# A change to a kernel

A Trainium2 kernel in Tile for eight cores. Each change is traced through the code before it is run; then its result is given, and at the end why.

## The inputs

From the reference program:

~~~python
D_MODEL = 1024
BATCH = 1
SEQ = 512
DEPTH = 2
N_MIXERS = 2
N_Q_HEADS = 16
N_KV_HEADS = 2
HEAD_DIM = 64
QKV_DIM = (N_Q_HEADS + 2 * N_KV_HEADS) * HEAD_DIM
WINDOW = 128
ATTN_BLOCK = 128
N_REL_BUCKETS = 32
REL_MAX_DISTANCE = 128
CONV_DIM = D_MODEL
CONV_WIDTH = 3
N_GROUPS = 4
EXPERTS_PER_GROUP = 8
N_EXPERTS = N_GROUPS * EXPERTS_PER_GROUP
TOP_K_IN_GROUP = 2
EXPERT_FF = 512
MOE_BLOCK = 128
RMS_EPS = 1e-5
N_ATTN_LAYERS = (DEPTH + 1) // 2
N_CONV_LAYERS = DEPTH // 2
kernel_name = "hybrid_swa_shortconv_hmoe"
_drawn_inputs = setup_float32
def setup_float32(seed: int = 0) -> dict:
    key = jax.random.key(0)
    ks = jax.random.split(key, 24)
    f32 = jnp.float32
    nrm = lambda k, shape, s: (jax.random.normal(k, shape, f32) * s)
    D = D_MODEL
    return {
        "x": nrm(ks[0], (BATCH, SEQ, D), 1.0),
        "norm_mix": 1.0 + nrm(ks[1], (DEPTH, D), 0.02),
        "norm_ffn": 1.0 + nrm(ks[2], (DEPTH, D), 0.02),
        "final_norm": 1.0 + nrm(ks[3], (D,), 0.02),
        "rel_bias": nrm(ks[4], (N_REL_BUCKETS, N_Q_HEADS), 0.5),
        "attn_w_qkv": nrm(ks[5], (N_ATTN_LAYERS, D, QKV_DIM), D ** -0.5),
        "attn_b_qkv": nrm(ks[6], (N_ATTN_LAYERS, QKV_DIM), 0.02),
        "attn_w_o": nrm(ks[7], (N_ATTN_LAYERS, N_Q_HEADS * HEAD_DIM, D), (N_Q_HEADS * HEAD_DIM) ** -0.5),
        "attn_b_o": nrm(ks[8], (N_ATTN_LAYERS, D), 0.02),
        "attn_sinks": nrm(ks[9], (N_ATTN_LAYERS, N_Q_HEADS), 1.0),
        "conv_w_in": nrm(ks[10], (N_CONV_LAYERS, D, 3 * CONV_DIM), D ** -0.5),
        "conv_w": nrm(ks[11], (N_CONV_LAYERS, CONV_WIDTH, CONV_DIM), CONV_WIDTH ** -0.5),
        "conv_w_out": nrm(ks[12], (N_CONV_LAYERS, CONV_DIM, D), CONV_DIM ** -0.5),
        "moe_w_group": nrm(ks[13], (DEPTH, D, N_GROUPS), D ** -0.5),
        "moe_b_group": nrm(ks[14], (DEPTH, N_GROUPS), 0.01),
        "moe_w_expert": nrm(ks[15], (DEPTH, D, N_EXPERTS), D ** -0.5),
        "moe_b_expert": nrm(ks[16], (DEPTH, N_EXPERTS), 0.01),
        "moe_w_gate_up": nrm(ks[17], (DEPTH, N_EXPERTS, D, 2 * EXPERT_FF), D ** -0.5),
        "moe_w_down": nrm(ks[18], (DEPTH, N_EXPERTS, EXPERT_FF, D), EXPERT_FF ** -0.5),
    }
def setup_float32(seed=0):
    import zlib
    import numpy as np
    out = dict(_drawn_inputs(seed))
    spreads = {}
    factors = {}
    for name, (base, spread) in spreads.items():
        noise = np.random.default_rng([zlib.crc32(name.encode()), seed]).standard_normal(out[name].shape)
        drawn = base * np.exp(spread * noise) if base else spread * noise
        out[name] = __import__('jax').numpy.asarray(drawn.astype(out[name].dtype))
    for name, factor in factors.items():
        out[name] = (out[name] * factor).astype(out[name].dtype)
    return out
def setup_inputs():
    return {k: jnp.asarray(v).astype(jnp.bfloat16) for k, v in setup_float32(0).items()}
~~~

## The kernel

This version passes the check below. Parts that the changes do not touch are left out, as marked.

~~~python
import numpy as np
import concourse.bass as bass
from concourse import mybir
from concourse.replica_groups import get_cc_xor_peer_info
BF = mybir.dt.bfloat16
HF = mybir.dt.float16
F32 = mybir.dt.float32
ALU = mybir.AluOpType
ACTF = mybir.ActivationFunctionType
AX = mybir.AxisListType
ALL = [list(range(8))]
CAP = 64
EPS = 1e-5
WARM = {"b": 3, "o": 3, "a": 4, "g0": 12, "g1": 12, "s": 3, "h": 3, "z": 4, "xc": 7, "y": 4}
POINTS = {
    "o0": (2, 1), "o1": (0, 1), "x0": (6, 1), "g0": (0, 1), "c00": (5, 1), "c01": (1, 1),
    "xc": (6, 1), "y0": (13, 1), "y1": (0, 1), "x1": (6, 1), "g1": (0, 1), "c10": (0, 0), "c11": (0, 0),
}
def input_shard_spec():
    r = ("core_a", "core_b", "hbm")
    return {
        "conv_w": (None, None, r),
    }
def _bucket_onehot():
    oh = np.zeros((33, 383), np.float32)
    for j in range(383):
        d = 255 - j
        if 0 <= d < 128:
            if d < 16:
                b = d
            else:
                b = 16 + int(np.float32(np.log(np.float32(d) / np.float32(16))) / np.float32(np.log(128 / 16)) * np.float32(16))
                b = min(b, 31)
            oh[b, j] = 1.0
        else:
            oh[32, j] = 1.0
    return oh
def _consts():
    p = np.arange(128)
    ident = np.eye(128)
    j2 = (p[:, None] % 64 == p[None, :] % 64) * 1.0
    u = (p[:, None] < 64) * (p[:, None] < (p[None, :] % 64)) * 1.0
    ones = np.ones((128, 128))
    iota = np.tile(np.repeat(np.arange(64.0), 4)[None, :], (128, 1))
    return np.concatenate([ident, j2, u, ones, iota], axis=1).astype(np.float16), np.concatenate([ident, ident[::-1]], axis=1)
def kernel(tc, ins, outs):
    import ml_dtypes
    nc = tc.nc
    V, A, P, T, G = nc.vector, nc.scalar, nc.sync, nc.tensor, nc.gpsimd
    out = outs[0][0]
    x_in = ins["x"][0]
    ch, cb = _consts()
    cst_d = nc.inline_tensor(ch, name="cst_d")
# ... lines 54 to 56 left out
    with contextlib.ExitStack() as es:
# ... lines 58 to 63 left out
        dp = es.enter_context(tc.tile_pool(name="dp", bufs=1, space=bass.MemoryType.DRAM))
        half = cp.tile([128, 1], F32, name="half")
        V.memset(half[:], -0.5)
        def order(later_, earlier):
            tc.add_manual_dep(
                later_.ins, earlier.ins.name,
                mybir.DependencyInfo(mybir.DependencyClass.NoSync, mybir.DependencyReason.SCHED_ONLY),
                reason="keep this order on the engine")
            return later_
        def rsqrt(o, i):
            ms = sp.tile([128, 1], F32, name="ms")
            V.tensor_scalar(ms[:], i, EPS, None, ALU.add)
            G.tensor_tensor(o, ms[:], half[:], op=ALU.pow)
        def ps(shape=(128, 512), dt=F32):
            return pp.tile(list(shape), dt, name="ps", tag="ps")
        cst = cp.tile([128, 768], HF, name="cst")
        cstb = cp.tile([128, 256], BF, name="cstb")
        rows = cp.tile([37, 128], BF, name="rows")
        rowm = cp.tile([16, 128], BF, name="rowm")
        oh = cp.tile([33, 384], BF, name="oh", tag="oh")
        rb = cp.tile([33, 16], BF, name="rb")
        V.memset(rb[32:33, :], -1e30)
        A.dma_start(out=cstb[:], in_=cstb_d[:])
        warm = cp.tile([128, 1], F32, name="warm")
        A.activation(warm[:], half[:], ACTF.Exp)
        A.dma_start(out=rowm[:], in_=ins["norm_mix"][:, :].rearrange("l (c p) -> (l c) p", p=128))
        G.dma_start(out=rb[0:32, :], in_=ins["rel_bias"][:, :])
        G.dma_start(out=oh[:, 0:383], in_=oh_d[:])
        def warmup(n, rhs, lhs, behind=None):
            pw = ps()
            w = rhs.free_size()
            for _ in range(n):
                mm = T.matmul(pw[:, 0:w], lhs, rhs, start=True, stop=True)
                if behind is not None:
                    order(mm, behind)
        gpid = G.partition_id()
        x = b8.tile([128, 4, 1024], BF, name="x", tag="b8")
# ... lines 101 to 111 left out
        sink = cp.tile([128, 2], BF, name="sink")
        G.dma_start(out=sink[:], in_=ins["attn_sinks"][:, bass.ds(gpid * 2, 2)].partition_broadcast(128))
        wqkv = ins["attn_w_qkv"][0].rearrange("(c p) n -> p c n", p=128)
        wqkv_t = wm.tile([128, 8, 384], BF, name="wqkv_t", tag="qkv")
# ... lines 116 to 121 left out
        def follow(ins_):
            if tail:
                order(ins_, tail[0])
            tail[:] = [ins_]
        def need(n):
            feed(n - nfed[0])
        def feed(n):
            for _ in range(max(0, min(n, len(stream)))):
                if small:
                    small.pop(0)()
                dst, src = stream.pop(0)
                ins_ = P.dma_start(out=dst(), in_=src)
                nfed[0] += 1
                deps = [prev[-4].ins.name] if len(prev) >= 4 else []
                if gate:
                    deps.append(gate.pop().ins.name)
                for d in deps:
                    tc.add_manual_dep(
                        ins_.ins, d,
                        mybir.DependencyInfo(mybir.DependencyClass.Sync, mybir.DependencyReason.DATA),
                        reason="pace the weight stream")
                follow(ins_)
                prev.append(ins_)
        def point(name, inst):
            n, held = POINTS[name]
            feed(n)
            gate[:] = [inst] if held else []
        def lazy(shape, name, tag, pool):
            box = []
            def get():
                if not box:
                    box.append(pool.tile(shape, BF, name=name, tag=tag))
                return box[0]
            return get
        def queue_wide(get, dram):
            src = dram.rearrange("(c p) n -> p c n", p=128)
            for c in range(8):
                stream.append((lambda c=c: get()[:, c, :], src[:, c, :]))
        wo = sp.tile([128, 1024], BF, name="wo", tag="hT", bufs=1)
        stream.append((lambda: wo[:], ins["attn_w_o"][0, bass.ds(pid * 128, 128), :]))
        def queue_experts(l):
            W = [(lazy([128, 8, 1024], "gu", "gu", wp), lazy([128, 4, 1024], "dn", "dn", wp)) for _ in range(4)]
            def gu(e):
                queue_wide(W[e][0], ins["moe_w_gate_up"][l, bass.ds(pid * 4 + e, 1)].rearrange("o k n -> (o k) n"))
            def dn(e, cs):
                dv = ins["moe_w_down"][l, bass.ds(pid * 4 + e, 1)].rearrange("o k n -> (o k) n").rearrange("(c p) n -> p c n", p=128)
                for c in cs:
                    stream.append((lambda c=c: W[e][1]()[:, c, :], dv[:, c, :]))
            def dnq(e, q):
                dv = ins["moe_w_down"][l, bass.ds(pid * 4 + e, 1)].rearrange("o k n -> (o k) n").rearrange("(c p) (f q n) -> p c f q n", p=128, f=2, q=2)
                for f in range(2):
                    stream.append((lambda f=f: W[e][1]()[:].rearrange("p c (f q n) -> p c f q n", f=2, q=2)[:, :, f, q, :], dv[:, :, f, q, :]))
# ... lines 174 to 184 left out
        bv = cp.tile([128, 64], BF, name="bv")
        xo = cp.tile([128, 512], BF, name="xo", tag="scr")
        bo = cp.tile([33, 1024], BF, name="bo")
        wr8 = cp.tile([128, 2, 36], BF, name="wr8")
        bes = []
        def later(o, i):
            small.append(lambda: follow(P.dma_start(out=o, in_=i)))
        ident = cst[:, 0:128]
# ... lines 193 to 196 left out
        identf = cp.tile([128, 128], F32, name="identf")
        jf = cp.tile([128, 128], F32, name="jf")
        ends = {}
        def seq(e, inst):
            if e in ends:
                order(inst, ends[e])
            ends[e] = inst
            return inst
        ssa = cp.tile([128, 4], F32, name="ssa")
        ssb = cp.tile([128, 4], F32, name="ssb")
        rs = cp.tile([128, 4], F32, name="rs")
        junk = cp.tile([128, 512], BF, name="junk")
        junk2 = cp.tile([128, 512], HF, name="junk2")
        wz = cp.tile([128, 512], HF, name="wz", tag="scr2")
# ... lines 211 to 213 left out
        rsb = cp.tile([16, 384], BF, name="rsb")
        G.memset(rsb[:], 0.0)
        ones16 = cp.tile([128, 128], HF, name="ones16", tag="oA")
        G.memset(ones16[:], 1.0)
        gmix = cp.tile([128, 16], F32, name="gmix")
        xnT = b8.tile([128, 8, 512], HF, name="xnT", tag="b8")
        pg_, pr = ps((128, 16), BF), ps()
        for t in range(4):
# ... lines 222 to 225 left out
            for c in range(8):
                mm = seq("T", T.transpose(pts[c // 2][:, c % 2, t * 128:(t + 1) * 128], x[:, t, c * 128:(c + 1) * 128], identb))
            seq("A", A.activation(junk[:, 0:512], x[:, t, 0:512], ACTF.Square, scale=1.0 / 32, accum_out=ssa[:, t:t + 1]))
            seq("V", V.scalar_tensor_tensor(junk2[:], x[:, t, 512:1024], 1.0 / 1024, x[:, t, 512:1024], ALU.mult, ALU.mult, accum_out=ssb[:, t:t + 1]))
            if t == 2:
                seq("V", V.tensor_copy(gmix[:], pg_[:]))
        pq, pk, pv = ps(), ps(), ps((128, 4, 128))
        def evac(c):
            pt = pts[c // 2][:, c % 2, :]
            if c not in (2, 3, 6):
                seq("V", V.tensor_scalar(xnT[:, c, :], pt, gmix[:, c:c + 1], None, ALU.mult))
            else:
                seq("A", A.activation(xnT[:, c, :], pt, ACTF.Copy, scale=gmix[:, c:c + 1]))
        for c in (0, 2, 1, 3):
            evac(c)
        seq("V", V.scalar_tensor_tensor(ssa[:], ssa[:], EPS, ssb[:], ALU.add, ALU.add))
        G.tensor_tensor(rs[:], ssa[:], half[:].to_broadcast([128, 4]), op=ALU.pow)
        seq("V", V.tensor_copy(rsb[:, 0:383], pr[0:16, 0:383]))
        for c in (4, 6, 5, 7):
            evac(c)
        warmup(WARM["b"], wz[:], wz[:, 0:128], behind=mm)
        rd = dp.tile([16, 384], BF, name="rd")
        follow(P.dma_start(out=cst[:, 0:256], in_=cst_d[:, 0:256]))
        feed(3)
        follow(P.dma_start(out=rd[:], in_=rsb[:]))
        feed(3)
        bias = cp.tile([128, 2, 256], BF, name="bias", tag="bias")
        for h in range(2):
            row = rd[bass.ds(pid * 2 + h, 1), :]
            src = bass.AP(tensor=row.tensor, offset=row.offset, ap=[[1, 128], [1, 256]])
            follow(P.dma_start(out=bias[:, h, :], in_=src))
        later(bv[:], bq[:, bass.ds(kvo + 1152, 64)].partition_broadcast(128))
        later(cst[:, 256:768], cst_d[:, 256:768])
        for l in range(2):
            later(wr8[:, l, 0:4], ins["moe_w_group"][l, bass.ds(pid * 128, 128), :])
            later(wr8[:, l, 4:36], ins["moe_w_expert"][l, bass.ds(pid * 128, 128), :])
        for f in range(2):
            fs = slice(f * 64, f * 64 + 64)
            later(xo[fs, :], x_in[bass.ds(pid * 64, 64), f * 512:(f + 1) * 512])
        later(bo[0:1, :], ins["attn_b_o"][:, :])
        later(bo[32:33, :], ins["final_norm"].rearrange("(o n) -> o n", o=1))
        for l in range(2):
            be = cp.tile([128, 36], BF, name=f"be{l}")
            later(be[:, 0:4], ins["moe_b_group"][l:l + 1, :].partition_broadcast(128))
            later(be[:, 4:36], ins["moe_b_expert"][l:l + 1, :].partition_broadcast(128))
            bes.append(be)
        feed(9)
        for i, c in enumerate((0, 2, 1, 3, 4, 6, 5, 7)):
            seq("T", T.matmul(pq[:], wq[:, c, :], xnT[:, c, :], start=(i == 0), stop=(i == 7)))
        dg = cp.tile([128, 4, 128], HF, name="dg", tag="h_b")
        for t in range(4):
            seq("V", V.tensor_scalar(dg[:, t, :], ident, rs[:, t:t + 1], None, ALU.mult))
        pR = ps()
        seq("T", T.matmul(pR[:], ones16[:], dg[:].rearrange("p t n -> p (t n)"), start=True, stop=True))
        rall = cp.tile([128, 512], F32, name="rall", tag="h_a")
        seq("A", A.activation(rall[:], pR[:], ACTF.Copy))
        pt = ps((128, 512), BF)
        seq("T", T.transpose(pt[:, 0:37], rows[:], identb[0:37, 0:37]))
        gcols = cp.tile([128, 38], F32, name="gcols")
        seq("V", V.tensor_copy(gcols[:, 16:37], pt[:, 16:37]))
        seq("V", V.tensor_scalar(gcols[:, 37:38], gcols[:, 35:36], 0.125, None, ALU.mult))
        G.tensor_copy(identf[:], ident)
        G.tensor_copy(jf[:], cst[:, 128:256])
        for c in range(8):
            for d in range(2):
# ... lines 291 to 294 left out
        qT = cp.tile([128, 512], HF, name="qT", tag="qT")
        kT = cp.tile([128, 514], HF, name="kT", tag="kT")
        qs = sp.tile([128, 512], F32, name="qs", tag="y")
        ks_ = sp.tile([128, 512], F32, name="ks", tag="y")
        nsink = cp.tile([128, 2, 2], F32, name="nsink")
        for i in range(2):
            cs = slice(i * 256, i * 256 + 256)
            seq("V", V.scalar_tensor_tensor(qs[:, cs], pq[:, cs], 0.125, rall[:, cs], ALU.mult, ALU.mult))
            seq("A", A.activation(qT[:, cs], qs[:, cs], ACTF.Identity, bias=gcols[:, 37:38]))
        vs = sp.tile([128, 4, 64], F32, name="vs", tag="th")
        for t in range(4):
            seq("A", A.activation(vs[:, t, :], pv[:, t, 0:64], ACTF.Copy, scale=rs[:, t:t + 1]))
        v = cp.tile([128, 4, 65], HF, name="v")
        V.memset(v[:, :, 64:65], 1.0)
# ... lines 309 to 311 left out
            seq("V", V.tensor_tensor(ks_[:, cs], pk[:, cs], rall[:, cs], op=ALU.mult))
            seq("V", V.tensor_scalar(kT[:, cs], ks_[:, cs], gcols[:, 36:37], None, ALU.add))
        seq("V", V.tensor_scalar(nsink[:], sink[:].unsqueeze(2).to_broadcast([128, 2, 2]), -1.0, None, ALU.mult))
# ... lines 315 to 327 left out
        oT = cp.tile([128, 512], HF, name="oT", tag="oT")
        es_ = cp.tile([128, 2, 2, 2], F32, name="es_")
        den = cp.tile([128, 2, 2, 2], F32, name="den")
        pos = [ps((128, 2, 2, 65)) for _ in range(2)]
        pbs = {}
        for pr_ in range(2):
            for h in range(2):
                s = sc[h, pr_]
                nm = sp.tile([128, 2], F32, name="nm", bufs=4)
                if pr_ == 0:
                    seq("V", V.tensor_reduce(nm[:, 0:1], s[:, 0, 128:256], axis=AX.X, op=ALU.max, negate=True))
                    seq("V", V.tensor_reduce(nm[:, 1:2], s[:, 1, :], axis=AX.X, op=ALU.max, negate=True))
                else:
                    seq("V", V.tensor_reduce(nm[:], s[:], axis=AX.X, op=ALU.max, negate=True))
                seq("V", V.tensor_tensor(nm[:], nm[:], nsink[:, h, :], op=ALU.min))
                G.tensor_tensor(es_[:, pr_, h, :], nm[:], nsink[:, h, :], op=ALU.subtract)
                pb = sp.tile([128, 2, 256], HF, name="pb", bufs=4)
# ... lines 345 to 350 left out
        def pv_of(pr_, h, eng):
# ... lines 352 to 354 left out
            pT = sp.tile([128, 4, 128], HF, name="pT", bufs=3)
# ... lines 356 to 361 left out
                seq("V", V.tensor_copy(pT[:, f0:, :], pt[:, f0:, :]))
            pts[h, pr_] = pT
        def pos_of(pr_, h):
            pT = pts[h, pr_]
            for bb in range(2):
                blk = pr_ * 2 + bb
                kbs = [1] if blk == 0 else [0, 1]
                for kb in kbs:
                    seq("T", T.matmul(pos[pr_][:, bb, h, :], pT[:, bb * 2 + kb, :], v[:, blk - 1 + kb, :], start=(kb == kbs[0]), stop=(kb == 1)))
        def norm_of(pr_):
            seq("V", V.tensor_tensor(den[:, pr_], pos[pr_][:, :, :, 64].rearrange("p b h -> p h b"), es_[:, pr_], op=ALU.add))
            seq("V", V.reciprocal(den[:, pr_], den[:, pr_]))
            on = sp.tile([128, 2, 2, 64], HF, name="on")
            seq("V", V.tensor_tensor(on[:], pos[pr_][:, :, :, 0:64], den[:, pr_].rearrange("p h b -> p b h").unsqueeze(3).to_broadcast([128, 2, 2, 64]), op=ALU.mult))
            return on
        def oT_of(pr_, on):
            pt = ps((128, 2, 128), HF)
            for bb in range(2):
                seq("T", T.transpose(pt[:, bb, :], on[:, bb].rearrange("p h d -> p (h d)"), ident))
            seq("A", A.activation(oT[:, pr_ * 256:(pr_ + 1) * 256], pt[:].rearrange("p b q -> p (b q)"), ACTF.Copy))
        pv_of(0, 0, "V")
        pv_of(0, 1, "V")
# ... lines 384 to 390 left out
        oT_of(0, on0)
        warmup(WARM["a"], wz[:, 0:256], wz[:, 0:128], behind=ends["T"])
        on1 = norm_of(1)
        oT_of(1, on1)
        nex = [0]
        def exchange(dst, src, behind=None, **kw):
            nex[0] += 1
            with tc.collective(replica_groups=ALL, shared_outs=[dst], sems=1, stream=f"x{nex[0]}") as cc:
                (recv,) = cc.sems
                if behind is not None:
                    go = sp.tile([128, 1], F32, name="go")
                    tc.add_manual_dep(
                        G.memset(go[:], 0.0).ins, behind.ins.name,
                        mybir.DependencyInfo(mybir.DependencyClass.Sync, mybir.DependencyReason.DATA),
                        reason="send behind the weights")
                inc = cc.remote_dma_broadcast_einops(dst, src, remote_sem=recv, **kw)
                cc.wait_inc(recv, inc, acquire=[dst])
        wra = cp.tile([128, 8, 72], BF, name="wra")
        exchange(wra[:], wr8[:].rearrange("p l n -> p (l n)"), repeat="R p f -> S p R f")
        wrf = []
        for l in range(2):
            w = cp.tile([128, 8, 36], F32, name=f"wrf{l}")
            G.tensor_tensor(w[:], wra[:, :, l * 36:(l + 1) * 36], gcols[:, 16 + 8 * l:24 + 8 * l].unsqueeze(2).to_broadcast([128, 8, 36]), op=ALU.mult)
            wrf.append(w)
        need(1)
        def project(name, lhs, w):
            part = b8.tile([128, 2, 8, 256], HF, name="part", tag="b8")
            rcv = b8.tile([128, 2, 8, 256], HF, name="rcv", tag="b8")
            wv_ = w[:].rearrange("p (f q n) -> p f q n", f=2, q=2)
            for k in range(2):
                for i in range(4):
                    pc = ps((128, 2, 256))
                    for r in range(2):
                        for f in range(2):
                            mm = T.matmul(pc[f * 64:f * 64 + 64, r, :], lhs[:, (2 * i + r) * 64:(2 * i + r) * 64 + 64], wv_[:, f, k, :], start=True, stop=True)
                    if i % 2 == 0:
                        A.activation(part[:, k, 2 * i:2 * i + 2, :], pc[:], ACTF.Copy)
                    else:
                        last = V.tensor_copy(part[:, k, 2 * i:2 * i + 2, :], pc[:])
                exchange(rcv[:, k], part[:, k], rearrange="R p S f -> S p R f")
                point(f"{name}{k}", last)
            return rcv, mm
        orcv, last_mm = project("o", oT, wo)
        warmup(WARM["o"], oT[:], ident, behind=last_mm)
        diag = cp.tile([128, 3, 128], HF, name="diag", tag="oh")
        for j in range(3):
            G.tensor_scalar(diag[:, j, :], ident, gcols[:, 32 + j:33 + j], None, ALU.mult)
        def add_square(o, s1, psum, res, keep=None):
            cut = 256 if isinstance(psum, list) else 320
            for k in range(2):
                ks = slice(0, cut) if k == 0 else slice(cut, 512)
                pk_ = psum[k][:, 0:256] if isinstance(psum, list) else psum[:, ks]
                if keep is None:
                    V.tensor_tensor(o[:, ks], pk_, res[:, ks], op=ALU.add)
                else:
                    V.scalar_tensor_tensor(o[:, ks], pk_, keep[:], res[:, ks], ALU.mult, ALU.add)
                if k == 0:
                    A.activation(junk[:, ks], o[:, ks], ACTF.Square, scale=1.0 / 32, accum_out=s1[:, k:k + 1])
                else:
                    V.scalar_tensor_tensor(junk2[:, 0:512 - cut], o[:, ks], 1.0 / 1024, o[:, ks], ALU.mult, ALU.mult, accum_out=s1[:, k:k + 1])
        def rstd_of(s1):
            pj = ps()
            for k in range(2):
                T.matmul(pj[:, 0:1], jf[:], s1[:, k:k + 1], start=(k == 0), stop=(k == 1))
            r1 = sp.tile([128, 1], F32, name="r1")
            rsqrt(r1[:], pj[:, 0:1])
            return r1
        h = cp.tile([128, 512], F32, name="h", tag="h_a")
        s1 = sp.tile([128, 2], F32, name="s1")
        phh = [ps(), ps()]
        for k in range(2):
            for f in range(2):
                T.matmul(phh[k][f * 64:f * 64 + 64, 0:256], ones[0:1, 0:64], bo[0:1, f * 512 + k * 256:f * 512 + k * 256 + 256], start=True, stop=False)
        for k in range(2):
            for R in range(8):
                mm = T.matmul(phh[k][:, 0:256], ident, orcv[:, k, R, :], start=False, stop=(R == 7))
        add_square(h, s1, phh, xo)
        def dense(l, h, xn2, gt):
            xT = sp.tile([128, 4, 2, 64], HF, name="xT", tag="xgT", bufs=1)
            pt = ps((128, 4, 128), HF)
            for j in range(4):
                T.transpose(pt[:, j, :], xn2[:, j * 128:(j + 1) * 128], ident)
            V.tensor_tensor(xT[:], pt[:].rearrange("p j (f t) -> p j f t", f=2),
                            gcols[:, 16 + 8 * l:24 + 8 * l].rearrange("p (f j) -> p j f", f=2).unsqueeze(3).to_broadcast([128, 4, 2, 64]), op=ALU.mult)
            gh = sp.tile([128, 32], F32, name="sel")
            V.tensor_scalar(gh[:], gt[:], 0.5, None, ALU.mult)
            with tc.For_i(0, 32, 1) as e:
                guv = ins["moe_w_gate_up"][l, bass.ds(e, 1)].rearrange("o (c p) n -> p (o c) n", p=128)
                dnv = ins["moe_w_down"][l, bass.ds(e, 1)].rearrange("o (c p) n -> p (o c) n", p=128)
                pe = ps((128, 8, CAP))
                for c2 in range(4):
                    wb = sp.tile([128, 2, 1024], BF, name="wb", tag=("S", "Sg")[c2 % 2], bufs=1)
                    P.dma_start(out=wb[:], in_=guv[:, 2 * c2:2 * c2 + 2, :])
                    for i in range(2):
                        c = 2 * c2 + i
                        for f in range(8):
                            T.matmul(pe[:, f, :], wb[:, i, f * 128:(f + 1) * 128], xT[:, c % 4, c // 4, :], start=(c == 0 and f == 0), stop=(c == 7 and f == 7))
                th = sp.tile([128, 4, CAP], F32, name="th")
                A.activation(th[:], pe[:, 0:4, :], ACTF.Tanh, scale=0.5)
                gg = sp.tile([128, 4, CAP], F32, name="gg")
                V.scalar_tensor_tensor(gg[:], th[:], 1.0, pe[:, 0:4, :], ALU.add, ALU.mult)
                a = sp.tile([128, 4, CAP], HF, name="a", bufs=4)
                V.tensor_tensor(a[:], gg[:], pe[:, 4:8, :], op=ALU.mult)
                py = ps()
                for c2 in range(2):
                    wb = sp.tile([128, 2, 1024], BF, name="wb", tag=("S", "Sg")[c2 % 2], bufs=1)
                    P.dma_start(out=wb[:], in_=dnv[:, 2 * c2:2 * c2 + 2, :])
                    for i in range(2):
                        k = 2 * c2 + i
                        for f in range(2):
                            T.matmul(py[f * 64:f * 64 + 64, :], a[:, k, :], wb[:, i, f * 512:(f + 1) * 512], start=(k == 0), stop=(k == 3))
                V.scalar_tensor_tensor(h[:], py[:], gh[:, bass.ds(e, 1)], h[:], ALU.mult, ALU.add)
        def moe(l, h, s1, W):
            hT = sp.tile([128, 4, 128], F32, name="hT", bufs=1)
            for j in range(0, 4, 2):
                pt = ps((128, 2, 128))
                for i in range(2):
                    T.transpose(pt[:, i, :], h[:, (j + i) * 128:(j + i + 1) * 128], identf[:])
                A.activation(hT[:, j:j + 2], pt[:], ACTF.Copy)
            r1 = rstd_of(s1)
            xn2 = sp.tile([128, 512], HF, name="xn2", tag="xn2", bufs=1)
            xa = b8.tile([128, 2, 8, 256], HF, name="xa", tag="b8")
            pl = ps()
            for i, c in enumerate((0, 4, 1, 5, 2, 6, 3, 7)):
                for d in range(2):
                    router_mm = T.matmul(pl[d * 64:d * 64 + 64, 0:36], hT[:, c % 4, (c // 4) * 64:(c // 4) * 64 + 64], wrf[l][:, c, :], start=(i == 0), stop=(i == 7))
            lg = sp.tile([128, 36], F32, name="lg")
            first = A.activation(xn2[:, 0:256], h[:, 0:256], ACTF.Copy, scale=r1[:])
            exchange(xa[:, 0], xn2[:, 0:256], repeat="R p f -> S p R f")
            point(f"x{l}", first)
            V.scalar_tensor_tensor(lg[:], pl[:, 0:36], r1[:], bes[l][:], ALU.mult, ALU.add)
            ngm = sp.tile([128, 1], F32, name="ngm")
            V.tensor_reduce(ngm[:], lg[:, 0:4], axis=AX.X, op=ALU.max, negate=True)
            ge = sp.tile([128, 4], F32, name="ge")
            gs = sp.tile([128, 1], F32, name="gs")
            A.activation(ge[:], lg[:, 0:4], ACTF.Exp, bias=ngm[:], accum_out=gs[:])
            V.reciprocal(gs[:], gs[:])
            gmask = sp.tile([128, 4], F32, name="gmask")
            V.tensor_scalar(gmask[:], lg[:, 0:4], ngm[:], 0.0, ALU.add, ALU.is_lt)
            em = sp.tile([128, 4, 8], F32, name="em")
            V.scalar_tensor_tensor(em[:], gmask[:].unsqueeze(2).to_broadcast([128, 4, 8]), -1e30, lg[:, 4:36].rearrange("p (g e) -> p g e", g=4), ALU.mult, ALU.add)
            emf = em[:].rearrange("p g e -> p (g e)")
            t8 = sp.tile([128, 8], F32, name="t8")
            V.max(t8[:], emf)
            mk = sp.tile([128, 32], HF, name="mk")
            V.tensor_scalar(mk[:], emf, t8[:, 1:2], None, ALU.is_ge)
            msk = sp.tile([128, 8, 4], HF, name="msk")
            exchange(msk[:], mk[:], rearrange="R p (S e) -> S p R e")
            nm1 = sp.tile([128, 1], F32, name="nm1")
            nm_i = V.tensor_scalar(nm1[:], t8[:, 0:1], -1.0, None, ALU.mult)
            second = V.tensor_scalar(xn2[:, 256:512], h[:, 256:512], r1[:], None, ALU.mult)
            order(second, nm_i)
            exchange(xa[:, 1], xn2[:, 256:512], repeat="R p f -> S p R f")
            ex = sp.tile([128, 32], F32, name="ex")
            A.activation(ex[:], emf, ACTF.Exp, bias=nm1[:])
            sel = sp.tile([128, 32], F32, name="sel")
            den2 = sp.tile([128, 1], F32, name="den2")
            V.scalar_tensor_tensor(sel[:], emf, t8[:, 1:2], ex[:], ALU.is_ge, ALU.mult, accum_out=den2[:])
            gt = sp.tile([128, 32], F32, name="gt")
            V.reciprocal(den2[:], den2[:])
            last = V.tensor_scalar(gt[:], sel[:], den2[:], gs[:], ALU.mult, ALU.mult)
            g4 = sp.tile([128, 8, 4], F32, name="g4")
            exchange(g4[:], gt[:], rearrange="R p (S e) -> S p R e")
            point(f"g{l}", last)
            warmup(WARM[f"g{l}"], cst[:, 0:512], ident, behind=router_mm)
            pp_ = ps((128, 8, 4))
            T.matmul(pp_[:], umat, msk[:], start=True, stop=False)
            for R in range(7):
                n = 7 - R
                mm = T.matmul(pp_[:, R + 1:, :], ones[0:64, :], msk[0:64, R:R + 1, :].to_broadcast([64, n, 4]), start=False, stop=(R == 6))
            pc_ = ps()
            for R in range(8):
                mm = T.matmul(pc_[:, 0:4], ones[0:64, :], msk[0:64, R, :], start=(R == 0), stop=(R == 7))
            warmup(WARM["s"], cst[:, 0:512], ident, behind=mm)
            t1 = sp.tile([128, 8, 4], F32, name="t1")
            V.scalar_tensor_tensor(t1[:], pp_[:], 1.0, msk[:], ALU.add, ALU.mult)
            posm = sp.tile([128, 8, 4], HF, name="posm")
            V.tensor_scalar(posm[:], t1[:], -1.0, None, ALU.add)
            S = sp.tile([128, 8, CAP, 4], HF, name="S", tag="S", bufs=1)
# ... lines 570 to 572 left out
            Sg = sp.tile([64, 8, 4, CAP], HF, name="Sg", tag="Sg", bufs=1)
            g4h = sp.tile([128, 8, 4], HF, name="g4h")
# ... lines 575 to 578 left out
            xgT = sp.tile([128, 8, 4, CAP], HF, name="xgT", tag="xgT", bufs=1)
            for j in range(4):
                pg = [ps(), ps()]
                for R in range(8):
                    for f in range(2):
                        hs = slice(f * 64, f * 64 + 64)
                        T.matmul(pg[f][:, 0:256], xa[hs, j // 2, R, (j % 2) * 128:(j % 2) * 128 + 128], S[hs, R].rearrange("p s e -> p (s e)"), start=(R == 0), stop=(R == 7))
                gc = 16 + 8 * l + j
                A.activation(xgT[:, j], pg[0][:, 0:256].rearrange("p (s e) -> p e s", e=4), ACTF.Copy, scale=gcols[:, gc:gc + 1])
                V.tensor_scalar(xgT[:, 4 + j], pg[1][:, 0:256].rearrange("p (s e) -> p e s", e=4), gcols[:, gc + 4:gc + 5], None, ALU.mult)
            cnt = sp.tile([128, 1], F32, name="cnt")
            V.tensor_reduce(cnt[:], pc_[:, 0:4], axis=AX.X, op=ALU.max)
            cnts = sp.tile([128, 8, 1], F32, name="cnts")
            exchange(cnts[:], cnt[:], repeat="R p f -> S p R f")
            cmx = sp.tile([128, 1], F32, name="cmx")
            V.tensor_reduce(cmx[:], cnts[:].rearrange("p r o -> p (r o)"), axis=AX.X, op=ALU.max)
            keep = sp.tile([128, 1], F32, name="keep")
            V.tensor_scalar(keep[:], cmx[:], CAP + 0.5, None, ALU.is_lt)
            over = sp.tile([128, 1], mybir.dt.int32, name="over")
            sgT, ys, acts = [], [], {}
            def up(e):
                gu = W[e][0]()
                a = sp.tile([128, 4, CAP], HF, name="a", bufs=4)
                for s_ in range(2):
                    pe = ps((128, 4, CAP))
                    for i, f in enumerate((2 * s_, 2 * s_ + 1, 4 + 2 * s_, 5 + 2 * s_)):
                        for n, c in enumerate((0, 4, 1, 5, 2, 6, 3, 7)):
                            T.matmul(pe[:, i, :], gu[:, c, f * 128:(f + 1) * 128], xgT[:, c, e, :], start=(n == 0), stop=(n == 7))
                    th = sp.tile([128, 2, CAP], F32, name="th")
                    A.activation(th[:], pe[:, 0:2, :], ACTF.Tanh, scale=0.5)
                    gg = sp.tile([128, 2, CAP], F32, name="gg")
                    V.scalar_tensor_tensor(gg[:], th[:], 1.0, pe[:, 0:2, :], ALU.add, ALU.mult)
                    V.tensor_tensor(a[:, 2 * s_:2 * s_ + 2, :], gg[:], pe[:, 2:4, :], op=ALU.mult)
                acts[e] = a
            def sel_t(pair):
                pt = ps((128, 8, 64), HF)
                for R in range(8):
                    T.transpose(pt[:, R, :], Sg[:, R, 2 * pair:2 * pair + 2, :].rearrange("p e s -> p (e s)"), ident[0:64, 0:64])
                sg = sp.tile([128, 8, 64], HF, name="sgT")
                V.tensor_copy(sg[:], pt[:])
                sgT.append(sg)
            yt = [sp.tile([128, 2, 2, 256], HF, name="y") for _ in range(2)]
            def down(pair, q, behind=None):
                py = ps((128, 2, 256))
                for k in range(4):
                    for i in range(2):
                        wd = W[2 * pair + i][1]()[:, k, :].rearrange("p (f q n) -> p f q n", f=2, q=2)
                        mm = T.matmul(py[i * 64:i * 64 + 64], acts[2 * pair + i][:, k, :], wd[:, :, q, :], start=(k == 0), stop=(k == 3))
                        if behind is not None:
                            order(mm, behind)
                if q == 0 or pair == 1:
                    A.activation(yt[pair][:, q], py[:], ACTF.Copy)
                else:
                    V.tensor_copy(yt[pair][:, q], py[:])
                return mm
            h2 = cp.tile([128, 512], F32, name=f"h2_{l}", tag="h_b")
            s2 = sp.tile([128, 2], F32, name="s1")
            rcvs = []
            mm_of = []
            def new_exchange(rcv=None):
                part = b8.tile([128, 2, 8, 256], HF, name="part", tag="b8")
                if rcv is None:
                    rcv = b8.tile([128, 2, 8, 256], HF, name="rcv", tag="b8")[:]
                rcvs.append((part, rcv))
            def combine(k):
                part = rcvs[-1][0]
                pcs = [ps((128, 2, 256)) for _ in range(4)]
                for p_ in range(2):
                    for i in range(4):
                        for r in range(2):
                            for f in range(2):
                                mm = T.matmul(pcs[i][f * 64:f * 64 + 64, r, :], sgT[p_][:, 2 * i + r, :], yt[p_][:, k, f, :], start=(p_ == 0 and r == 0), stop=(p_ == 1 and r == 1))
                                if p_ == 0 and mm_of:
                                    order(mm, mm_of[0])
                mm_of[:] = [mm]
                for i in range(4):
                    if i % 2 == 0:
                        A.activation(part[:, k, 2 * i:2 * i + 2, :], pcs[i][:], ACTF.Copy)
                    else:
                        last = V.tensor_copy(part[:, k, 2 * i:2 * i + 2, :], pcs[i][:])
                return last
            def send(k, last):
                part, rcv = rcvs[-1]
                exchange(rcv[:, k], part[:, k], rearrange="R p S f -> S p R f")
                point(f"c{l}{k}", last)
            def total(n, k):
                for R in range(8):
                    mm = T.matmul(pr2[k][:, 0:256], ident, rcvs[n][1][:, k, R, :],
                             start=(n == 0 and R == 0), stop=(n == len(rcvs) - 1 and R == 7))
                return mm
            base = 1 if l == 0 else 56
            need(base + 8)
            up(0)
# ... lines 672 to 675 left out
            if l == 1:
                last_ = wm.tile([128, 2, 2, 8, 256], BF, name="last", tag="wo")
                order(G.memset(last_[:, 0], 0.0), last_sg)
                fa.extend([last_[:, 0, k] for k in range(2)])
            need(base + 24)
            down(0, 0)
            down(0, 1)
            need(base + 32)
            up(2)
            need(base + 40)
            up(3)
            need(base + 48)
            new_exchange(last_[:, 1].bitcast(HF) if l == 1 else None)
            for k in range(2):
                mm_of[:] = [down(1, k, mm_of[0] if mm_of else None)]
                last = combine(k)
                send(k, last)
            if l == 1:
                warmup(7, cst[:, 0:512], ident, behind=mm_of[0])
            order(V.tensor_scalar(over[:], cmx[:], CAP + 0.5, None, ALU.is_gt), last)
            flag = nc.values_load(over[0:1, 0:1], min_val=0, max_val=1)
            with tc.If(flag > 0, preferred_fallthrough_block=False):
                dense(l, h, xn2, gt)
            pr2 = [ps(), ps()]
            for n in range(len(rcvs)):
                for k in range(2):
                    mm = total(n, k)
            if l == 0:
                warmup(WARM["h"], cst[:, 0:512], ident, behind=mm)
            add_square(h2, s2, pr2, h, keep)
            return h2, s2, r1
        cin_get = lazy([128, 8, 3, 128], "cin", "qkv", wm)
        wout = wm.tile([128, 1024], BF, name="wout", tag="wo")
        wci = ins["conv_w_in"][0].rearrange("(c p) n -> p c n", p=128)
        for k in range(3):
            for c in range(2):
                cs = slice(c * 4, c * 4 + 4)
                stream.append((lambda k=k, cs=cs: cin_get()[:, cs, k, :], wci[:, cs, bass.ds(pid * 128 + k * 1024, 128)]))
        stream.append((lambda: wout[:], ins["conv_w_out"][0, bass.ds(pid * 128, 128), :]))
        W1 = queue_experts(1)
        fa = []
        h2, s1, r0 = moe(0, h, s1, W0)
        fg = cp.tile([128, 512], BF, name="fg", tag="bias")
        pfg = ps()
        for f in range(2):
            T.matmul(pfg[f * 64:f * 64 + 64, :], ones[32:33, 0:64], bo[32:33, f * 512:(f + 1) * 512], start=True, stop=True)
        A.activation(fg[:], pfg[:], ACTF.Copy)
        xc = sp.tile([128, 512], HF, name="xn2", tag="xn2", bufs=1)
        ir0 = sp.tile([128, 1], F32, name="ir0")
        V.reciprocal(ir0[:], r0[:])
        xca = b8.tile([128, 2, 8, 256], HF, name="xca", tag="b8")
        pts = [ps((128, 2, 2, 64), HF) for _ in range(2)]
        for k in range(2):
            ks = slice(k * 256, k * 256 + 256)
            V.tensor_scalar(xc[:, ks], h2[:, ks], r0[:], None, ALU.mult)
            for j in range(2):
                xc_mm = T.transpose(pts[k][:, j].rearrange("p f t -> p (f t)"), xc[:, (2 * k + j) * 128:(2 * k + j + 1) * 128], ident)
        xcT = [cp.tile([128, 2, 2, 64], HF, name=f"xcT{k}", tag="oT") if k == 0 else sp.tile([128, 2, 2, 64], HF, name="xcT", tag="fo0", bufs=1) for k in range(2)]
        for k in range(2):
            last = V.tensor_tensor(xcT[k][:], pts[k][:], gmix[:, 8:16].rearrange("p (f j) -> p j f", f=2)[:, 2 * k:2 * k + 2, :].unsqueeze(3).to_broadcast([128, 2, 2, 64]), op=ALU.mult)
            exchange(xca[:, k], xcT[k][:].rearrange("p j f t -> p (j f t)"), repeat="R p f -> S p R f")
        point("xc", last)
        r1 = rstd_of(s1)
        ratio = sp.tile([128, 1], F32, name="ratio")
        V.tensor_tensor(ratio[:], r1[:], ir0[:], op=ALU.mult)
        ratios = sp.tile([128, 8, 1], F32, name="ratios")
        exchange(ratios[:], ratio[:], repeat="R p f -> S p R f")
        warmup(WARM["xc"], cst[:, 0:512], ident, behind=xc_mm)
        need(56)
        cin = cin_get()
        gates = [ps((128, 8, 64)) for _ in range(3)]
        for half_ in range(2):
            for k in (1, 2, 0):
                if half_ == 1 and k == 2:
                    dr = sp.tile([64, 8, 64], HF, name="dr", tag="sgT")
# ... lines 751 to 761 left out
        ra2 = sp.tile([128, 512], F32, name="ra2", tag="y")
        A.activation(ra2[:], pR[:], ACTF.Square)
        ra = sp.tile([128, 512], F32, name="ra", tag="y")
        A.activation(ra[:], pR[:], ACTF.Copy)
        cgs = cp.tile([128, 512], F32, name="cgs", tag="scr2")
        V.tensor_tensor(cgs[:], cg, ra2[:], op=ALU.mult)
        z = cp.tile([128, 514], HF, name="z", tag="kT")
# ... lines 769 to 773 left out
        bgs = cp.tile([128, 512], F32, name="bgs", tag="h_a")
        V.tensor_tensor(bgs[:], bg, ra[:], op=ALU.mult)
        yc = cp.tile([128, 512], HF, name="yc", tag="qT")
        last = V.tensor_tensor(yc[:], pcv[:], bgs[:], op=ALU.mult)
# ... lines 778 to 783 left out
        h3 = cp.tile([128, 512], F32, name="h3", tag="h_a")
        s1 = sp.tile([128, 2], F32, name="s1")
        add_square(h3, s1, pho, h2)
        h4, s1, _ = moe(1, h3, s1, W1)
        hg = sp.tile([128, 512], F32, name="hg", tag="y")
# ... lines 789 to 793 left out
        for k in range(2):
            fo.append(sp.tile([128, 256], BF, name=f"fo{k}", bufs=1))
# ... lines 796 to 816 left out
~~~

## The check

Each version is built for the chip and then run in the instruction-level simulator with its race detector on. The run must end, and the outputs must be finite and agree with the reference within bounds. A version can fail by a data race, a semaphore race, a deadlock, NaN or inf, wrong values, a read of memory that it has not written, or a refusal by the build. The simulator fills memory that was never written with NaN and refuses most reads of bytes that still belong to an earlier tile. Tile gives a tile its slot at its first write; tiles of one tag take their slots in the order in which the code first writes them, while other ready work may be reordered; a deadlock over slots is found when the kernel is built.

## Change 1, to the kernel above

~~~diff
--- before.py
+++ after.py
@@ -11,7 +11,7 @@
 ALL = [list(range(8))]
 CAP = 64
 EPS = 1e-5
-WARM = {"b": 3, "o": 3, "a": 4, "g0": 12, "g1": 12, "s": 3, "h": 3, "z": 4, "xc": 7, "y": 4}
+WARM = {"b": 3, "o": 3, "a": 4, "g0": 9, "g1": 9, "s": 3, "h": 3, "z": 4, "xc": 7, "y": 4}
 POINTS = {
     "o0": (2, 1), "o1": (0, 1), "x0": (6, 1), "g0": (0, 1), "c00": (5, 1), "c01": (1, 1),
     "xc": (6, 1), "y0": (13, 1), "y1": (0, 1), "x1": (6, 1), "g1": (0, 1), "c10": (0, 0), "c11": (0, 0),
@@ -413,6 +413,13 @@
             G.tensor_tensor(w[:], wra[:, :, l * 36:(l + 1) * 36], gcols[:, 16 + 8 * l:24 + 8 * l].unsqueeze(2).to_broadcast([128, 8, 36]), op=ALU.mult)
             wrf.append(w)
         need(1)
+        def evac2(part, k, i, pc):
+            if i % 2 == 0:
+                return A.activation(part[:, k, 2 * i:2 * i + 2, :], pc[:], ACTF.Copy)
+            if i == 1:
+                return V.tensor_copy(part[:, k, 2:4, :], pc[:])
+            V.tensor_copy(part[:, k, 6, :], pc[:, 0, :])
+            return A.activation(part[:, k, 7, :], pc[:, 1, :], ACTF.Copy)
         def project(name, lhs, w):
             part = b8.tile([128, 2, 8, 256], HF, name="part", tag="b8")
             rcv = b8.tile([128, 2, 8, 256], HF, name="rcv", tag="b8")
@@ -423,10 +430,7 @@
                     for r in range(2):
                         for f in range(2):
                             mm = T.matmul(pc[f * 64:f * 64 + 64, r, :], lhs[:, (2 * i + r) * 64:(2 * i + r) * 64 + 64], wv_[:, f, k, :], start=True, stop=True)
-                    if i % 2 == 0:
-                        A.activation(part[:, k, 2 * i:2 * i + 2, :], pc[:], ACTF.Copy)
-                    else:
-                        last = V.tensor_copy(part[:, k, 2 * i:2 * i + 2, :], pc[:])
+                    last = evac2(part, k, i, pc)
                 exchange(rcv[:, k], part[:, k], rearrange="R p S f -> S p R f")
                 point(f"{name}{k}", last)
             return rcv, mm
@@ -516,8 +520,6 @@
                     router_mm = T.matmul(pl[d * 64:d * 64 + 64, 0:36], hT[:, c % 4, (c // 4) * 64:(c // 4) * 64 + 64], wrf[l][:, c, :], start=(i == 0), stop=(i == 7))
             lg = sp.tile([128, 36], F32, name="lg")
             first = A.activation(xn2[:, 0:256], h[:, 0:256], ACTF.Copy, scale=r1[:])
-            exchange(xa[:, 0], xn2[:, 0:256], repeat="R p f -> S p R f")
-            point(f"x{l}", first)
             V.scalar_tensor_tensor(lg[:], pl[:, 0:36], r1[:], bes[l][:], ALU.mult, ALU.add)
             ngm = sp.tile([128, 1], F32, name="ngm")
             V.tensor_reduce(ngm[:], lg[:, 0:4], axis=AX.X, op=ALU.max, negate=True)
@@ -533,9 +535,11 @@
             t8 = sp.tile([128, 8], F32, name="t8")
             V.max(t8[:], emf)
             mk = sp.tile([128, 32], HF, name="mk")
-            V.tensor_scalar(mk[:], emf, t8[:, 1:2], None, ALU.is_ge)
+            mk_i = V.tensor_scalar(mk[:], emf, t8[:, 1:2], None, ALU.is_ge)
             msk = sp.tile([128, 8, 4], HF, name="msk")
             exchange(msk[:], mk[:], rearrange="R p (S e) -> S p R e")
+            exchange(xa[:, 0], xn2[:, 0:256], repeat="R p f -> S p R f")
+            point(f"x{l}", mk_i)
             nm1 = sp.tile([128, 1], F32, name="nm1")
             nm_i = V.tensor_scalar(nm1[:], t8[:, 0:1], -1.0, None, ALU.mult)
             second = V.tensor_scalar(xn2[:, 256:512], h[:, 256:512], r1[:], None, ALU.mult)
@@ -595,7 +599,7 @@
             keep = sp.tile([128, 1], F32, name="keep")
             V.tensor_scalar(keep[:], cmx[:], CAP + 0.5, None, ALU.is_lt)
             over = sp.tile([128, 1], mybir.dt.int32, name="over")
-            sgT, ys, acts = [], [], {}
+            sgT, acts, up_mm = [], {}, []
             def up(e):
                 gu = W[e][0]()
                 a = sp.tile([128, 4, CAP], HF, name="a", bufs=4)
@@ -603,7 +607,7 @@
                     pe = ps((128, 4, CAP))
                     for i, f in enumerate((2 * s_, 2 * s_ + 1, 4 + 2 * s_, 5 + 2 * s_)):
                         for n, c in enumerate((0, 4, 1, 5, 2, 6, 3, 7)):
-                            T.matmul(pe[:, i, :], gu[:, c, f * 128:(f + 1) * 128], xgT[:, c, e, :], start=(n == 0), stop=(n == 7))
+                            up_mm[:] = [T.matmul(pe[:, i, :], gu[:, c, f * 128:(f + 1) * 128], xgT[:, c, e, :], start=(n == 0), stop=(n == 7))]
                     th = sp.tile([128, 2, CAP], F32, name="th")
                     A.activation(th[:], pe[:, 0:2, :], ACTF.Tanh, scale=0.5)
                     gg = sp.tile([128, 2, CAP], F32, name="gg")
@@ -640,22 +644,25 @@
                 if rcv is None:
                     rcv = b8.tile([128, 2, 8, 256], HF, name="rcv", tag="b8")[:]
                 rcvs.append((part, rcv))
+            def combine_of(pcs, k, p_, blocks):
+                for i in blocks:
+                    for r in range(2):
+                        for f in range(2):
+                            mm = T.matmul(pcs[i][f * 64:f * 64 + 64, r, :], sgT[p_][:, 2 * i + r, :], yt[p_][:, k, f, :], start=(p_ == 0 and r == 0), stop=(p_ == 1 and r == 1))
+                            if mm_of:
+                                order(mm, mm_of[0])
+                mm_of[:] = [mm]
             def combine(k):
                 part = rcvs[-1][0]
                 pcs = [ps((128, 2, 256)) for _ in range(4)]
-                for p_ in range(2):
-                    for i in range(4):
-                        for r in range(2):
-                            for f in range(2):
-                                mm = T.matmul(pcs[i][f * 64:f * 64 + 64, r, :], sgT[p_][:, 2 * i + r, :], yt[p_][:, k, f, :], start=(p_ == 0 and r == 0), stop=(p_ == 1 and r == 1))
-                                if p_ == 0 and mm_of:
-                                    order(mm, mm_of[0])
-                mm_of[:] = [mm]
+                if k == 0:
+                    mm_of[:] = [up_mm[0]]
+                    combine_of(pcs, k, 0, (0, 1))
+                mm_of[:] = [down(1, k, mm_of[0])]
+                combine_of(pcs, k, 0, (2, 3) if k == 0 else range(4))
+                combine_of(pcs, k, 1, range(4))
                 for i in range(4):
-                    if i % 2 == 0:
-                        A.activation(part[:, k, 2 * i:2 * i + 2, :], pcs[i][:], ACTF.Copy)
-                    else:
-                        last = V.tensor_copy(part[:, k, 2 * i:2 * i + 2, :], pcs[i][:])
+                    last = evac2(part, k, i, pcs[i])
                 return last
             def send(k, last):
                 part, rcv = rcvs[-1]
@@ -687,19 +694,18 @@
             need(base + 48)
             new_exchange(last_[:, 1].bitcast(HF) if l == 1 else None)
             for k in range(2):
-                mm_of[:] = [down(1, k, mm_of[0] if mm_of else None)]
                 last = combine(k)
                 send(k, last)
+            pr2 = [ps(), ps()]
             if l == 1:
-                warmup(7, cst[:, 0:512], ident, behind=mm_of[0])
+                mm = total(0, 0)
+                warmup(4, cst[:, 0:512], ident, behind=mm)
             order(V.tensor_scalar(over[:], cmx[:], CAP + 0.5, None, ALU.is_gt), last)
             flag = nc.values_load(over[0:1, 0:1], min_val=0, max_val=1)
             with tc.If(flag > 0, preferred_fallthrough_block=False):
                 dense(l, h, xn2, gt)
-            pr2 = [ps(), ps()]
-            for n in range(len(rcvs)):
-                for k in range(2):
-                    mm = total(n, k)
+            for k in range(l, 2):
+                mm = total(0, k)
             if l == 0:
                 warmup(WARM["h"], cst[:, 0:512], ident, behind=mm)
             add_square(h2, s2, pr2, h, keep)
~~~

### Trace

1. Hunks in order.
   - `WARM` g0 and g1 go from 12 to 9: fewer throwaway matmuls into one `pw` bank.
   - New `evac2`: blocks 0, 2 on ScalarE, block 1 on VectorE, block 3 split: row 6 VectorE, row 7 ScalarE, both out of one PSUM tile.
   - `project` uses it; `last` becomes its return value.
   - In `moe`, the exchange of `xa[:, 0]` and `point(f"x{l}", ...)` move behind the `msk` exchange; the gate becomes `mk_i`.
   - `ys` goes, `up_mm` comes; `up` records its last matmul.
   - `combine` now calls `down(1, k, ...)`, in pieces through `combine_of`.
   - `pr2` is made before the `If`; for l=1 `total(0, 0)` runs before it; the l=1 warmup is 4.
   - The last totals are `for k in range(l, 2)`.

2. Warmups. `pw` is written by `start=True` matmuls and read by nobody. The counts 9 and 4 stay above zero, so the tile is still written. Nothing depends on the number.

3. `evac2`, coverage and legality. i=0 writes rows 0-1, i=1 writes `2:4`, i=2 writes 4-5, i=3 writes 6 and 7. All eight rows of `part[:, k]` are written. `pc[:, 0, :]` is [128,256] fp32, the target [128,256] fp16 in SBUF. Both engines may read PSUM and write SBUF. Every branch returns an instruction.

4. Does block 3 make a bank collision? `pc` is 2*256*4 = 2048 bytes, one whole bank, and VectorE and ScalarE each read half of it in all four quadrants. The Trainium skill's PSUM page says that two engines reading one bank and quadrant at once raise the collision error, even at disjoint columns. So the order must come from somewhere. Both reads go through one tile, and Tile's bank overlap tracking serializes any same-bank pair of two engines within a tensor, reads included. The second copy therefore gets a wait on the first. The exchange reads all of `part[:, k]` and takes dependencies on all five writers.

5. What does a ScalarE `last` do to its users? In `project` and `send` it goes to `point`, thence to `gate` and to a Sync dependency of a weight DMA. The passing code already gated on a ScalarE instruction (`point(f"x{l}", first)`), though `point("g0", last)` with n=0 feeds nothing and overwrites that gate, so it was never consumed. The edge kind is Sync/DATA, which becomes a semaphore wait whatever the producer's engine. For o1, the DMA fed at x0 waits on the block 3 copy, which depends on attention and `wo` only; `wo` was queued earlier on the stream, so there is no cycle.

6. The other user is `order(V.tensor_scalar(over[:], ...), last)`, now a NoSync SCHED_ONLY edge from VectorE to ScalarE. Could it lose needed order? `over` reads `cmx`, written by VectorE's `tensor_reduce`; `nc.values_load` reads `over`. Both are tracked data dependencies, and the edge carries no data. The edge points backwards in program order, so it adds no cycle. Whether a cross-engine edge of that kind is accepted is not stated; nothing printed rejects it. A small residual risk stays here.

7. The moved exchange. It reads `xn2[:, 0:256]`, written by `first` beforehand. `second` writes `xn2[:, 256:512]`, disjoint columns. `xa[:, 0]` is first read by the gather matmuls with `j // 2` = 0, long after. No other b8 tile is first written between the old and new place, so the b8 order of first writes is the same. All eight cores run the same sequence of exchanges, each with its own stream name from `nex`, so the renumbering is the same everywhere.

8. Feeding. x0 feeds 6 in both versions, and no `need` or `point` lies between the old and new place. The counter `nfed` is therefore equal at each later `need(base + ...)`. `mk_i` is a VectorE result of the router path; like `first`, it is overwritten by `point(f"g{l}", last)` before another DMA is fed.

9. Names. `up_mm` is set by every `up`; the value at `combine(0)` is the last matmul of `up(3)`, since `need(base + 40)` and `up(3)` come before. `ys` has no printed reader. Lines 672 to 675 are left out; the reads of `sgT` sit after them as before.

10. `combine(0)` by hand. `mm_of = [up_mm[0]]`. `combine_of(pcs, 0, 0, (0, 1))` writes pcs[0] and pcs[1] from `sgT[0]` and `yt[0][:, 0]`; `down(0, 0)` wrote the latter. Then `down(1, 0, mm_of[0])` fills `py`, evacuated by ScalarE to `yt[1][:, 0]`. Next come blocks 2, 3 of pair 0, then all four of pair 1, reading `yt[1][:, 0]`. `combine(1)`: `mm_of` is the last matmul of k=0, `down(1, 1)` first, then range(4) twice. Every block gets pair 0 once and pair 1 once.

11. Accumulation bits. Does a later start wipe a partial sum? Within pcs[0], r=0 f=0 starts on partitions 0-63 and clears the bank's bits there; r=0 f=1 starts on 64-127, other quadrants. r=1 finds clear bits and overwrites columns 256-511. Pair 1 has start False and adds. `down` between them has its own tile `py`, another bank. Each bank sees one start per quadrant pair, before any later write there.

12. Slots and order. First writes for k=0 run pcs[0], pcs[1], py, pcs[2], pcs[3]. The pool's buffer count is left out, but py frees after a ScalarE copy that needs only `down`'s matmuls. k=0 already held four pcs together; with py now between, the peak is five: pcs[0], pcs[1], py, pcs[2], pcs[3], if py is not yet freed. In the old `combine`, py followed by four pcs gave five also. The `order` edges all point backwards on TensorE, so no cycle arises: `down` waits for pair 0 blocks 0, 1, which need nothing from `down(1, 0)`.

13. The total before the `If`, l=1. `total(0, 0)` reads `rcvs[0][1][:, 0, R, :]`, filled by `send(0, last)` above with `acquire=[dst]`; TensorE gets its wait. `len(rcvs)` is 1, from the one printed `new_exchange`, so stop falls at R=7 and the group is closed before `dense`. Sends 0 and 1 on every core precede this total and do not depend on it, so no core holds back a peer. After the `If`, k=1 only: pr2[1] starts and stops. For l=0, `range(0, 2)` gives both totals after the `If`.

14. Can `dense` spoil pr2[0]? It stays live until `add_square`, and dense's `pt`, `pe`, `py` take other slots, two live tiles never sharing a bank. `dense` changes `h`, which `total` does not read; `add_square` reads `h` afterwards. For l=0 the pr2 slots are taken only at the first write, after the `If`.

15. Weighing. No fault follows from the printed lines. The riskiest new access is the pair of reads of `pc` in block 3 by two engines; Tile's same-bank serialization in one tensor closes it. Next comes the NoSync edge from `over` to a ScalarE copy, harmless as far as data goes. Forecast: the version should pass.

Verdict before the run: it passes the check (chance of passing: 87 in 100).

### Result

The version read memory that it had not written, or went out of bounds.

~~~text
concourse.bass_interp.WorkerFailure: Worker process crashed during simulation: 1 (exit code 1), 2 (exit code 1), 3 (exit code 1), 4 (exit code 1), 5 (exit code 1), 6 (exit code 1), 7 (exit code 1), 8 (exit code 1)
Worker 1 raised RuntimeError: Attempt to read data for sbuf tensor be0_255 (id: 36) accessed memory that's partially uninitialized
(The other workers' errors are in this exception's `raised`, and on stderr.)
~~~

## Trying a fix

Worker 1 reports that a read of `be0` met bytes only partly written. `be0` is filled by two entries of `small`, and `feed` issues one entry per weight DMA. The printed `later` calls put `be[:, 0:4]` eleventh and `be[:, 4:36]` twelfth. `feed(9)` and `point("o0")`, with 2, issue eleven; `o1` feeds 0. The twelfth went out with `x0`. The change moved that `point` behind `lg`, which reads `bes[0]`, so columns 4 to 35 are read before any load of them is issued. Left-out feeds likely add nothing, as "partially" fits this count. The repair must issue the load before `lg`. Draining `small` there keeps the moved exchange, the weight counts and the gates; `be1`, thirteenth and fourteenth, goes out too.

~~~diff
--- before.py
+++ after.py
@@ -521,4 +521,6 @@
             lg = sp.tile([128, 36], F32, name="lg")
             first = A.activation(xn2[:, 0:256], h[:, 0:256], ACTF.Copy, scale=r1[:])
+            while small:
+                small.pop(0)()
             V.scalar_tensor_tensor(lg[:], pl[:, 0:36], r1[:], bes[l][:], ALU.mult, ALU.add)
             ngm = sp.tile([128, 1], F32, name="ngm")
~~~

Both parts of `be0` are now issued before `lg`, so the read waits for them. The drained loads follow the `o0` weight DMAs through `follow`, as the twelfth did before the change; none waits on `lg` or `mk_i`, so no cycle forms. `nfed` is untouched, and in layer 1 `small` is empty. What remains is what the early stop hid, among it the split evacuation in `combine`, the interleaved `combine` itself and the total before the `If`, none with a visible fault. Chance of passing: 88 in 100.

The patched version passed the check.

The run confirms that draining `small` before `lg` closes the fault and that the rest of the change passes the check; it was not run on a chip, and its other hunks were not tested one by one. The patch cures the fault. It gives up spacing the last three loads between the weight DMAs of `x0`. That left-out feeds add nothing was a guess, marked as "likely".

## Why change 1 failed

Tile takes dependencies from each tile's access history as it traces: a read waits only for writes traced before it, so a load traced later is ordered after the read. Before the change, `point("x0", ...)` stood just ahead of `lg`, and its drain of `small` supplied the load. A chip would be harmed (not run): the 32 expert logits of layer 0 would take leftover SBUF bytes as bias.

The trace in hindsight. Step 8 fell short at "The counter `nfed` is therefore equal at each later `need(base + ...)`." The count is right, but it covers weights alone. The printed body of `feed` also runs `small.pop(0)()`, so moving a `point` moves small loads past whatever it jumps over.

Step 7 checked the moved block for `xn2`, `xa`, the b8 order and the numbering of the exchanges. It never asked what the jumped-over instructions read; the first of them reads `bes[l][:]`.

Step 15 is false: "No fault follows from the printed lines" is refuted by counting the `later` calls against the feeds. The forecast of a pass was wrong. The patched version keeps the split of block 3 and passes.

To carry over. When a call that drains a queue of deferred loads is moved past other instructions, number the queue's entries, add up the drains before each jumped-over read, and check that every load of its operand is traced first.
